# A change to a kernel

A Trainium2 kernel in raw Bass. Each change is traced through the code before it is run; then its result is given, and at the end why.

## The inputs

From the reference program:

~~~python
D_MODEL = 1024
BATCH = 1
SEQ = 256
DEPTH = 1
HEAD_DIM = 64
RMS_EPS = 1e-6
NEG_INF = -1e30
ATTN_SCALE = HEAD_DIM ** -0.5
POOL_WIDTH = 512
POOL_GROUPS = 4
POOL_GROUP_DIM = POOL_WIDTH // POOL_GROUPS
POOL_WINDOWS = (2, 4, 8, 16)
SWA_Q_HEADS = 8
SWA_KV_HEADS = 2
SWA_GROUP = SWA_Q_HEADS // SWA_KV_HEADS
SWA_WINDOW = 128
SWA_BLOCK = 128
SWA_WIDTH = SWA_Q_HEADS * HEAD_DIM
SWA_KV_WIDTH = SWA_KV_HEADS * HEAD_DIM
MOBA_HEADS = 8
MOBA_BLOCK = 256
MOBA_TOPK = 3
MOBA_Q_CHUNK = 64
MOBA_WIDTH = MOBA_HEADS * HEAD_DIM
N_BRANCH = 3
IN_SIZES = (POOL_WIDTH, POOL_WIDTH,
            SWA_WIDTH, SWA_KV_WIDTH, SWA_KV_WIDTH, SWA_WIDTH,
            MOBA_WIDTH, MOBA_WIDTH, MOBA_WIDTH, MOBA_WIDTH,
            N_BRANCH * D_MODEL)
IN_WIDTH = sum(IN_SIZES)
DEPTH_2 = 2
CHUNK = 64
LEFT_CHUNKS = 8
BAND_CHUNKS = LEFT_CHUNKS + 1
BAND = BAND_CHUNKS * CHUNK
MIX_WIDTH = D_MODEL
RWKV_WIDTH = MIX_WIDTH // 2
ATT_WIDTH = MIX_WIDTH - RWKV_WIDTH
DECAY_LORA = 64
def setup_inputs(seed=0):
    out = dict(first_inputs(seed))
    for name, value in second_inputs(seed + 1).items():
        if name != "x":
            out[name + "_2"] = value
    return out
def setup_inputs(seed=0):
    import zlib
    import numpy as np
    out = dict(_drawn_inputs(seed))
    spreads = {}
    factors = {'sink_logits': 8.0,
     'l0_a0_2': 3.565,
     'l0_k_k_2': 4.249,
     'l0_lnx_b_2': 6.618,
     'l1_pw1_b_2': 6.966,
     'l1_dw_b_2': 3.564,
     'l1_ln_b_2': 7.48,
     'l1_pw2_b_2': 4.721}
    for name, (base, spread) in spreads.items():
        noise = np.random.default_rng([zlib.crc32(name.encode()), seed]).standard_normal(out[name].shape)
        drawn = base * np.exp(spread * noise) if base else spread * noise
        out[name] = __import__('jax').numpy.asarray(drawn.astype(out[name].dtype))
    for name, factor in factors.items():
        out[name] = (out[name] * factor).astype(out[name].dtype)
    return out
~~~

## The kernel

This version passes the check below. Parts that the changes do not touch are left out, as marked.

~~~python
from contextlib import ExitStack
import math
import numpy as np
import concourse.bass as bass
from concourse import mybir
F32 = mybir.dt.float32
F32R = mybir.dt.float32r
ALU = mybir.AluOpType
ACT = mybir.ActivationFunctionType
AX_X = mybir.AxisListType.X
P = 128
T = 256
NT = T // P
DM = 1024
KC = DM // P
HD = 64
# ... lines 17 to 25 left out
SHIFTS = 4
TAP_GROUPS = 8
# ... lines 28 to 84 left out
        self.units, self.uses, self.count, self.done = [], {}, [0] * 8, {}
        self.turn = 0
    def use(self, name, bank=None):
        if bank is None:
            bank = self.turn
            self.turn ^= 1
        assert name not in self.uses
        self.uses[name] = (bank, self.count[bank])
        self.count[bank] += 1
        return name
# ... lines 95 to 97 left out
def plan():
# ... lines 99 to 107 left out
        for b, bank in enumerate(banks):
# ... lines 109 to 166 left out
    for pair in range(2):
# ... lines 168 to 201 left out
                    for b in range(4):
                        s.use(f"dn{tag}_{b}", 4 + b)
                s.unit("D", down, 256 * (i - 1), 0, f"dn{tag}_3" if i == FF_STEPS else None)
    ffn("f0", "l0_ffn_up_2", "l0_ffn_down_2")
    norm("n4")
    for i in range(4):
# ... lines 208 to 214 stand in the diff
RW_ORDER = (6, 2, 3, 0, 1, 4, 5)
DOWN = {"f0": "l0_ffn_down_2", "f1": "l1_ffn_down_2"}
UP = {"f0": "l0_ffn_up_2", "f1": "l1_ffn_up_2"}
GAIN = {"n0": "norm_g", "n2": "l0_norm_mix_2", "f0": "l0_norm_ffn_2", "n4": "l1_norm_mix_2",
        "f1": "l1_norm_ffn_2"}
def build(nc, A, consts_d, ext_d, out_d):
# ... lines 221 to 225 left out
    def mat(name):
        a = A[name]
        return a[0] if len(a.shape) == 3 else a
    def vec(name):
        a = A[name]
        return a[0] if len(a.shape) == 2 else a
    ctx = ExitStack()
    with ctx:
        def sb(name, shape, dt=F32):
            return ctx.enter_context(nc.sbuf_tensor(name, shape, dt))
        sems = {}
        def E(name):
            if name not in sems:
                sems[name] = ctx.enter_context(nc.semaphore(name))
            return sems[name]
# ... lines 241 to 247 left out
        xn = sb("xn", [P, NT, DM])
# ... lines 249 to 257 left out
        with ExitStack() as split_ctx:
            xh = split_ctx.enter_context(nc.sbuf_tensor("xh", [P, KC, T], F32R))
            xl = split_ctx.enter_context(nc.sbuf_tensor("xl", [P, KC, T], F32R))
        over = sb("over", [P, 2 * KC * T])
        NSLOT = 13
        arena = sb("arena", [P, NSLOT * 1024])
        banks = ctx.enter_context(nc.psum_tensor("banks", [P, 8, 512], F32))
# ... lines 265 to 270 left out
        def slot(n, count=1):
            return arena[:, n * 1024:(n + count) * 1024]
        def oslot(n, count=1):
            return over[:, n * 1024:(n + count) * 1024]
        def chunks(ap):
            return ap.rearrange("p (c t) -> p c t", t=T)
        def tiles(ap):
            return ap.rearrange("p (s n) -> p s n", s=NT)
        def vcol(name, i=0):
            return vt[:, VROW[name] + i:VROW[name] + i + 1]
        MS = small[:, 0:2]
        SS = small[:, 116:120]
        RSTD, RSQ, MHALF, NMAX = small[:, 2:4], small[:, 4:6], small[:, 6:8], small[:, 8:24]
        DEN, ES = small[:, 24:40], small[:, 40:56]
        HSCALE, EPSG, EPSL = small[:, 72:76], small[:, 76:77], small[:, 77:78]
# ... lines 286 to 288 left out
        hln = small[:, 56:72]
# ... lines 290 to 320 left out
        LD, aT, gT = (ap.rearrange("p c t -> p (c t)") for ap in (ytmp[:, :, :], extra_t[:, :, :], chunks(slot(6))))
        kk, rk, Lc, Pprev = spare(1, 8), spare(0, 8), spare(1, 0), spare(0, 0)
        Pc, Pinv, bonus = slot(9), LD, oslot(3)
        aTil, bTil, kTil, rTil = Pprev, kk, slot(1), slot(0)
        bHat, kHat = rk, Lc
        Bn, Kn, Vn = tiles(slot(3)), tiles(slot(10)), tiles(slot(11))
        Z = oslot(0, 2).rearrange("p (w s h d) -> p w s h d", w=2, s=NT, h=8)
        An = Z[:, 0, :, :, :].rearrange("p s h d -> p s (h d)")
        tset = [[half for pair in places for half in (pair[:, 0:512], pair[:, 512:1024])]
                for places in ((slot(2), kHat, bHat), (slot(9), oslot(2), extra_t.rearrange("p i n -> p (i n)")))]
        WT = chunks(slot(2))
        def products(g):
            return slot((7, 9, 8, 12)[g])
        def S(c):
            place = extra_t if c < 4 else over[:, 2048:3072].rearrange("p (i n) -> p i n", i=2)
            return place[:, (c % 4) // 2, (c % 2) * 256:(c % 2) * 256 + 256]
        SA = tiles(slot(4))
        YT = chunks(LD)
        centred, ysq = chunks(spare(0, 8)), chunks(spare(1, 8))
# ... lines 340 to 347 stand in the diff
            return arena[:, at:at + 8 * UCOLS].rearrange("p (j q t) -> p j q t", j=2, q=4)
        def tap_blocks(i):
            return yover[:, (i % 2) * 2048:(i % 2) * 2048 + 2048].rearrange("p (g b m) -> p g b m", g=TAP_GROUPS, m=32)
        filled = [E(f"filled{b}") for b in range(8)]
        emptied = [E(f"emptied{b}") for b in range(8)]
        def bank(name):
            return banks[:, PL.uses[name][0], :]
        def wait_full(eng, name):
            b, n = PL.uses[name]
            eng.wait_ge(filled[b], n + 1)
        def wait_empty(eng, name):
            b, n = PL.uses[name]
            eng.wait_ge(emptied[b], n + 1)
        def full(name):
            return filled[PL.uses[name][0]]
        def empty(name):
            return emptied[PL.uses[name][0]]
# ... lines 365 to 369 left out
        def head_views(a):
            kind, h = divmod(a, 8)
            hp, pair = HD * (h % 2), h // 2
# ... lines 373 to 383 left out
        def _(sp):
            sp.dma_start(cst[:, 0:P], consts_d[:, 0:P]).then_inc(E("ident_loaded"), 16)
            for s in range(NT):
                sp.dma_start(xn[:, s, :], A["x"][0, s * P:(s + 1) * P, :]).then_inc(E(f"x_loaded{s}"), 16)
            for n in range(NU):
# ... lines 389 to 391 left out
                rows, cols = {"TH": (512, 512), "N": (512, 512), "D": (256, 1024)}.get(kind, (1024, 256))
# ... lines 393 to 397 left out
            for n, (s, a, b) in enumerate(OUT_PIECES):
                sp.wait_ge(E("out_ready"), n + 1)
                sp.dma_start(out_d[0, s * P:(s + 1) * P, a:b], xn[:, s, a:b]).then_inc(E("out_stored"), 16)
            sp.wait_ge(E("out_stored"), 16 * len(OUT_PIECES))
        @block.gpsimd
        def _(pool):
            nc.gpsimd.memset(MHALF, -0.5).then_inc(E("pool_consts"), 1)
            nc.gpsimd.memset(EPSG, 64e-5).then_inc(E("pool_consts"), 1)
            nc.gpsimd.memset(EPSL, 1e-5).then_inc(E("pool_consts"), 1)
# ... lines 407 to 427 left out
            pool.dma_start(poolw, A["pool_w"][0].rearrange("g c d -> c g d")).then_inc(E("poolw_loaded"), 16)
# ... lines 429 to 439 left out
            pool.dma_start(extr[:, 0:257], A["l0_rel_bias_2"]).then_inc(E("rel_loaded"), 16)
            pool.wait_ge(E("rel_loaded"), 16)
            nc.gpsimd.tensor_copy(extr[:, 257:384], extr[:, 256:257].broadcast_to([8, 127])).then_inc(E("rel_extended"), 1)
# ... lines 443 to 459 left out
            pool.dma_start(lora[0:64, 0, :], A["l0_w2_2"]).then_inc(E("lora_loaded"), 16)
            pool.dma_start(lora[64:128, 1, :], A["l0_a2_2"]).then_inc(E("lora_loaded"), 16)
            pool.dma_start(lora[:, 2, :], A["l0_g2_2"]).then_inc(E("lora_loaded"), 16)
            wait_empty(pool, "bo0")
            wait_empty(pool, "bo1")
            for c in range(4):
                nc.gpsimd.tensor_scalar(chunks(bonus)[:, c, :], chunks(bonus)[:, c, :], vcol("l0_lnx_b_2", c), None,
                                        ALU.add).then_inc(E("bonus_shifted"), 1)
# ... lines 468 to 472 left out
            for c in range(4):
                nc.gpsimd.tensor_scalar(chunks(gT)[:, c, :], chunks(gT)[:, c, :], vcol("l0_lnx_w_2", c), None,
                                        ALU.mult).then_inc(E("gates_folded"), 1)
            rows_rstd()
            for c in range(8):
# ... lines 478 to 483 stand in the diff
                for q in range(4):
                    for r in range(SHIFTS):
# ... lines 486 to 494 stand in the diff
        @block.scalar
        def _(act):
            chain = [0]
            unit = [0]
            ysplit = [0]
            def mark(ins):
                chain[0] += 1
                ins.then_inc(E("act_steps"), 1)
            def sync():
                act.wait_ge(E("act_steps"), chain[0])
            def split(u):
# ... lines 506 to 510 left out
                nc.scalar.activation(wh[:, u % WBUFS, :], raw[:, u % RAWS, :], ACT.Copy).then_inc(E("hi_split"), 1)
# ... lines 512 to 514 left out
            def copy_out(dst, name, cols=512, scale=1.0):
# ... lines 516 to 519 left out
                nc.scalar.activation(dst, src, ACT.Copy, scale=scale).then_inc(empty(name), 1)
            def squares(residual=None, gain=False):
# ... lines 522 to 537 left out
            def split_norm(tag):
                for q in range(4):
                    wait_full(act, f"{tag}_t{q}")
                    for i in range(2):
                        k = 2 * q + i
                        nc.scalar.activation(xh[:, k, :], bank(f"{tag}_t{q}")[:, i * T:(i + 1) * T], ACT.Copy,
                                             scale=vcol(GAIN[tag], k)).then_inc(E("norm_hi"), 1)
            def silu_tanh(name, k):
# ... lines 546 to 548 left out
                nc.scalar.activation(thb[:, k % 2, 0:512], bank(name), ACT.Tanh, scale=0.5).then_inc(E("silu_tanh"), 1)
# ... lines 550 to 565 left out
            def heads_step(s, n):
                pair = s // 2
                if s % 2 == 0 and s:
                    for a in (2 * pair - 2, 2 * pair - 1):
# ... lines 570 to 572 left out
                        nc.scalar.activation(ptb[:, a % 2, :], bank(f"pt{a}")[:, 0:384], ACT.Copy).then_inc(empty(f"pt{a}"), 1)
# ... lines 574 to 580 left out
            def heads_moved(s, base, n):
                pair = (base + s) // 2
                if s % 2 == 0 and s:
                    for a in (2 * pair - 2, 2 * pair - 1):
                        wait_full(act, f"pt{a}")
                        wait_full(act, f"o{a // 2 - 1}")
                        nc.scalar.activation(ptb[:, a % 2, :], bank(f"pt{a}")[:, 0:384], ACT.Copy).then_inc(empty(f"pt{a}"), 1)
                elif s > 1:
                    wait_full(act, f"o{pair - 1}")
# ... lines 590 to 607 left out
            nc.scalar.activation(vt[:, 8:NVROWS], bank("vec1")[:, 256 + 8:256 + NVROWS], ACT.Copy)\
                .then_inc(empty("vec1"), 1)
# ... lines 610 to 619 left out
            nc.scalar.activation(omu, vt[:, b:b + 14], ACT.Copy, scale=-1.0, bias=1.0).then_inc(E("vec_cols_ready"), 1)
# ... lines 621 to 689 left out
            for n, u in enumerate(RW_ORDER):
# ... lines 691 to 702 left out
                elif n == 1:
                    for tag, dst, bias in (("z", LD, HW0), ("a", aT, HA0)):
                        for i in range(2):
                            wait_full(act, f"{tag}{i}")
                            for j in range(2):
# ... lines 708 to 710 left out
                                if j:
                                    ins.then_inc(empty(f"{tag}{i}"), 1)
# ... lines 713 to 716 left out
                elif n == 2:
# ... lines 718 to 722 left out
                    nc.scalar.activation(rk, kk, ACT.Square).then_inc(E("kk_squares"), 1)
                elif n == 3:
                    wait_full(act, "kn")
                    nc.scalar.activation(rk[:, 0:T], bank("kn")[:, 0:T], ACT.Sqrt).then_inc(empty("kn"), 1)
                elif n == 5:
                    act.wait_ge(E("prev_log"), 1)
                    nc.scalar.activation(Pc, Lc, ACT.Exp).then_inc(E("decay_exps"), 1)
                    nc.scalar.activation(Pinv, Lc, ACT.Exp, scale=-1.0).then_inc(E("decay_exps"), 1)
# ... lines 731 to 750 left out
            for pair in range(2):
                for i, (name, who) in enumerate(INVERSE):
                    for g in (2 * pair, 2 * pair + 1):
# ... lines 754 to 757 left out
                        if name == "AV":
                            wait_full(act, use)
                            tt, par = divmod(g, 2)
                            nc.scalar.activation(Z[:, 1, tt, par::2, :],
                                                 bank(use)[:, 0:256].rearrange("p (h d) -> p h d", h=4), ACT.Copy)\
                                .then_inc(empty(use), 1)
# ... lines 764 to 775 left out
            def group_squares(t):
                wait_empty(act, f"gm{t}")
                nc.scalar.activation(ysq[:, :, half(t)], centred[:, :, half(t)], ACT.Square).then_inc(E("gn_squares"), 1)
            def group_deviation(t):
                wait_full(act, f"gv{t}")
                nc.scalar.activation(group_sd[:, half(t)], bank(f"gv{t}")[:, 0:P], ACT.Sqrt, scale=1.0 / HD, bias=EPSG)\
                    .then_inc(empty(f"gv{t}"), 1)
# ... lines 783 to 788 left out
            for t in range(NT):
                act.wait_ge(E("rwkv_out"), t + 1)
                nc.scalar.activation(yh[:, 0:4, half(t)], centred[:, :, half(t)], ACT.Copy).then_inc(E("rwkv_hi"), 1)
            for _ in range(2):
                next_unit()
            def ffn(tag, k0, residual):
                split_norm(tag)
                squares(residual)
                for i in range(FF_STEPS + 1):
                    if i < FF_STEPS:
# ... lines 799 to 804 left out
                        nc.scalar.activation(ytmp[:, k % 2, :], bank(name), ACT.Relu).then_inc(empty(name), 1)
# ... lines 806 to 808 left out
                        nc.scalar.activation(yh[:, 2 * (i % 3):2 * (i % 3) + 2, :], chunks(ytmp[:, k % 2, :]),
                                             ACT.Square).then_inc(E("hidden_hi"), 1)
# ... lines 811 to 815 left out
            def taps_out(i):
                wait_full(act, f"taps{i}")
                for j in range(2):
                    c = 2 * i + j
                    nc.scalar.activation(acc[:, c, :], bank(f"taps{i}")[:, j * T:(j + 1) * T], ACT.Identity, scale=0.5,
                                         bias=vcol("l1_dw_b_2", c)).then_inc(empty(f"taps{i}") if j else E("convolved"), 1)
            for i in range(4):
                next_unit()
                if i == 3:
                    taps_out(0)
                if i:
                    act.wait_ge(E("glu"), i)
                for tag, dst, fn, scale, bias in (("pa", ytmp, ACT.Identity, 1.0, lambda c: vcol("l1_pw1_b_2", c)),
                                                  ("pb", thb, ACT.Tanh, 0.5, lambda c: hb[:, c:c + 1])):
                    if tag == "pb":
                        next_unit()
                    wait_full(act, f"{tag}{i}")
                    for j in range(2):
                        ins = nc.scalar.activation(dst[:, 0, j * T:(j + 1) * T], bank(f"{tag}{i}")[:, j * T:(j + 1) * T],
                                                   fn, scale=scale, bias=bias(2 * i + j))
                        if j:
# ... lines 837 to 864 stand in the diff
            squares("dnf1")
        @block.vector
        def _(dve):
            chain = [0]
            unit = [0]
            ysplit = [0]
            def mark(ins):
                chain[0] += 1
                ins.then_inc(E("dve_steps"), 1)
                return chain[0]
            def sync(n=None):
                dve.wait_ge(E("dve_steps"), n or chain[0])
            def split(u):
# ... lines 878 to 882 left out
                nc.vector.tensor_tensor(wl[:, u % WBUFS, :], raw[:, u % RAWS, :], wh[:, u % WBUFS, :].bitcast(F32),
                                        ALU.subtract).then_inc(E("lo_split"), 1)
# ... lines 885 to 918 left out
            def split_norm(tag, qs=range(4)):
                for q in qs:
                    xsplits[0] += 2
                    dve.wait_ge(E("norm_hi"), xsplits[0])
                    for i in range(2):
# ... lines 924 to 927 left out
                        if i:
                            ins.then_inc(empty(f"{tag}_t{q}"), 1)
                        else:
                            mark(ins)
            def silu(name, k):
                dve.wait_ge(E("silu_tanh"), k + 1)
                nc.vector.scalar_tensor_tensor(out=sz[k // 2][:, 2 * (k % 2):2 * (k % 2) + 2, :],
                                               in0=chunks(thb[:, k % 2, 0:512]), scalar=1.0, in1=chunks(bank(name)),
                                               op0=ALU.add, op1=ALU.mult).then_inc(empty(name), 1)
            def split_y(chunk, n):
# ... lines 938 to 940 left out
                nc.vector.tensor_tensor(yl[:, chunk:chunk + n, :], chunks(ytmp[:, k % 2, 0:n * T]),
                                        yh[:, chunk:chunk + n, :].bitcast(F32), ALU.subtract).then_inc(E("y_lo"), 1)
            def scores(a):
# ... lines 944 to 949 left out
                if a < 16:
                    mask = const("mask_swa" if a < 8 else "mask_causal")
                    nc.vector.scalar_tensor_tensor(out=buf, in0=src[:, 0:384], scalar=SCALE, in1=mask, op0=ALU.mult,
                                                   op1=ALU.add).then_inc(empty(f"sc{a}"), 1)
                else:
# ... lines 955 to 957 left out
                    nc.vector.scalar_tensor_tensor(out=buf[:, P:384], in0=src[:, P:384], scalar=SCALE,
                                                   in1=b[:, T - 1::-1], op0=ALU.mult, op1=ALU.add)\
                        .then_inc(empty(f"sc{a}"), 1)
# ... lines 961 to 982 left out
            def heads_out(s, base):
                pair = (base + s) // 2 - 1
                if base == 0:
                    k = ysplit[0]
                    wait_full(dve, f"o{pair}")
                    nc.vector.scalar_tensor_tensor(out=ytmp[:, k % 2, 0:T], in0=bank(f"o{pair}")[:, 0:T], scalar=0.5,
                                                   in1=sz[1 + pair // 4][:, pair % 4, :], op0=ALU.mult, op1=ALU.mult)\
                        .then_inc(empty(f"o{pair}"), 1)
# ... lines 991 to 1229 left out
            for pair in range(2):
                for i, (name, who) in enumerate(INVERSE):
                    for g in (2 * pair, 2 * pair + 1):
# ... lines 1233 to 1254 left out
                        elif name == "ZZ":
                            tt, par = divmod(g, 2)
                            wait_empty(dve, f"Z1_{g}")
                            nc.vector.tensor_tensor(Z[:, :, tt, par::2, :].rearrange("p w h d -> p h w d"),
                                                    bank(use).rearrange("p (h w d) -> p h w d", h=4, w=2),
                                                    ts[0].rearrange("p (h w d) -> p h w d", h=4, w=2), ALU.add)\
                                .then_inc(empty(use), 1)
                    if name == "GD":
                        for g in (2 * pair, 2 * pair + 1):
# ... lines 1264 to 1266 left out
                            nc.vector.tensor_tensor(four(ts[4]), four(ts[0]), idb, ALU.add).then_inc(E("series_begun"), 1)
# ... lines 1268 to 1275 left out
            for c in range(NCH):
# ... lines 1277 to 1284 left out
                for par in range(2):
                    use = f"sa{'eo'[par]}{c}"
                    wait_full(dve, use)
                    nc.vector.tensor_tensor(heads_of(SA[pb:pb + C, tt, :])[:, par::2, :], heads_of(bank(use)[pb:pb + C, 0:T]),
                                            Z[pb:pb + C, 1, tt, par::2, :], ALU.add).then_inc(empty(use), 1)
                upto = const("upinc32").rearrange("p (o t) -> p o t", o=1).broadcast_to([P, 2, P])
                for par in range(2):
# ... lines 1292 to 1294 left out
                    nc.vector.tensor_tensor(products(2 * tt + par)[:, at:at + T].rearrange("p (h t) -> p h t", h=2),
                                            bank(use)[:, 0:T].rearrange("p (h t) -> p h t", h=2), upto, ALU.mult)\
                        .then_inc(empty(use), 1)
                if c < NCH - 1:
                    wait_full(dve, f"st{c}")
                    sync()
                    nc.vector.tensor_tensor(S(c + 1), bank(f"st{c}")[:, 0:T], decayed, ALU.add).then_inc(empty(f"st{c}"), 1)
            def half(ap, t):
                return chunks(ap)[:, :, t * P:(t + 1) * P]
            def centre(t):
                wait_full(dve, f"gm{t}")
                wait_empty(dve, f"y{t}")
                nc.vector.scalar_tensor_tensor(out=centred[:, :, t * P:(t + 1) * P], in0=bank(f"gm{t}").rearrange("p (c t) -> p c t", c=4),
                                               scalar=-1.0 / HD, in1=half(LD, t), op0=ALU.mult, op1=ALU.add)\
                    .then_inc(empty(f"gm{t}"), 1)
# ... lines 1310 to 1313 left out
            def normalize(t):
# ... lines 1315 to 1317 left out
                nc.vector.tensor_tensor(y, y, bank(f"gv_b{t}").rearrange("p (c t) -> p c t", c=4), ALU.mult)\
                    .then_inc(empty(f"gv_b{t}"), 1)
            def gate_and_shift(t):
# ... lines 1321 to 1324 left out
                nc.vector.tensor_tensor(y, y, half(bonus, t), ALU.add).then_inc(E("rwkv_out"), 1)
# ... lines 1326 to 1362 left out
            def ffn_add(tag, s, c):
                name = f"dn{tag}_{2 * s + c}"
                wait_full(dve, name)
                nc.vector.scalar_tensor_tensor(out=xn[:, s, 512 * c:512 * c + 512], in0=bank(name),
                                               scalar=RSQ[:, s:s + 1], in1=xn[:, s, 512 * c:512 * c + 512],
                                               op0=ALU.mult, op1=ALU.add).then_inc(empty(name), 1)
# ... lines 1369 to 1373 left out
            def glu(i):
                wait_empty(dve, f"pa{i}")
                wait_empty(dve, f"pb{i}")
                nc.vector.scalar_tensor_tensor(out=upad[:, 2 * i:2 * i + 2, PAD:PAD + T], in0=chunks(thb[:, 0, 0:512]),
                                               scalar=1.0, in1=chunks(ytmp[:, 0, :]), op0=ALU.add, op1=ALU.mult)\
                    .then_inc(E("glu"), 1)
            def build_taps(i):
                if i >= 2:
                    wait_full(dve, f"taps{i - 2}")
                weights = dwt[:, :].rearrange("p (g b o) -> p g b o", g=TAP_GROUPS, o=1)[:, :, 8 * i:8 * i + 8, :]
                eye = const("eye32").rearrange("p (a b m) -> p a b m", a=1, b=1)
                nc.vector.tensor_tensor(tap_blocks(i), eye.broadcast_to([P, TAP_GROUPS, 8, 32]),
                                        weights.broadcast_to([P, TAP_GROUPS, 8, 32]), ALU.mult)\
                    .then_inc(E("taps_built"), 1)
            for i in range(4):
                next_unit()
# ... lines 1390 to 1431 stand in the diff
            dve.wait_ge(E("gain_loaded"), 32)
            def scale_out(t, a, b):
                nc.vector.scalar_tensor_tensor(out=xn[:, t, a:b], in0=xn[:, t, a:b], scalar=RSTD[:, t:t + 1],
                                               in1=gfin[:, a:b], op0=ALU.mult, op1=ALU.mult).then_inc(E("out_ready"), 1)
            ffn_add("f1", 0, 0), ffn_add("f1", 0, 1)
            mean_squares(0).then_inc(E("mean_square"), 1)
            ffn_add("f1", 1, 0), ffn_add("f1", 1, 1)
            rstd_of(0)
            scale_out(0, 0, DM)
            mean_squares(1).then_inc(E("mean_square"), 1)
            rstd_of(1)
            scale_out(1, 0, DM // 2)
            scale_out(1, DM // 2, DM)
        @block.tensor
        def _(pe):
            mm = nc.tensor.matmul
            seen = [0] * 8
            unit = [0]
            def take(name):
                b, n = PL.uses[name]
                assert n == seen[b], name
                seen[b] += 1
                if n:
                    pe.wait_ge(emptied[b], n)
                return bank(name)
            def give(ins, name):
                ins.then_inc(full(name), 1)
            def wait_chunk(source, k):
# ... lines 1460 to 1466 stand in the diff
                mm(out, hh, mh, start=start, stop=False)
                mm(out, hh, ml, start=False, stop=False)
                return mm(out, hl, mh, start=False, stop=stop)
            def arrived(u):
                assert u == unit[0], (u, unit)
                unit[0] += 1
                pe.wait_ge(E("hi_split"), u + 1)
                pe.wait_ge(E("lo_split"), u + 1)
            def w_views(u, cols):
                return (wh[:, u % WBUFS, :].rearrange("p (j n) -> p j n", n=cols),
                        wl[:, u % WBUFS, :].rearrange("p (j n) -> p j n", n=cols))
            def t_unit(name, source=None, halves=False):
# ... lines 1479 to 1481 left out
                out = take(name)
# ... lines 1483 to 1573 left out
            def heads_step(s, base, n):
                first = (base + s) // 2 * 2
# ... lines 1576 to 1709 left out
            for n, u in enumerate(RW_ORDER):
                t_unit(f"rw{u}", None if n else "n2")
                if n == 1:
                    pe.wait_ge(E("lora_loaded"), 48)
                    pe.wait_ge(E("xw_tanh"), 1)
                    for i in range(2):
                        outs = [take(f"z{i}"), take(f"a{i}")]
                        for j in range(2):
                            c = 2 * i + j
                            last = [mm(out[:, j * T:(j + 1) * T], lora[rows, m, c * P:(c + 1) * P], xwa[rows, :],
# ... lines 1720 to 1832 left out
            def both_parities(one, n=4):
                for p in range(n):
                    last = [one(p, par) for par in range(2)]
# ... lines 1836 to 1933 left out
            def ffn(tag, k0):
                for i in range(FF_STEPS + 1):
# ... lines 1936 to 1944 left out
                    for s in range(NT):
                        for c in range(2):
# ... lines 1947 to 1950 left out
                            for k in range(2):
                                cs, rs = slice(512 * c, 512 * c + 512), slice(s * P, (s + 1) * P)
                                ins = three(banks[:, b, :], yh[:, buf + k, rs], yl[:, buf + k, rs], h[:, k, cs], l[:, k, cs],
                                            j == 0 and k == 0, j == FF_STEPS - 1 and k == 1)
                            if j == FF_STEPS - 1:
                                give(ins, f"dn{tag}_{2 * s + c}")
                    if j < FF_STEPS - 1:
                        ins.then_inc(E("unit_summed"), 1)
            ffn("f0", 0)
            norm_transposes("n4")
# ... lines 1961 to 1998 stand in the diff
def kernel(**inputs):
    import concourse.bacc as bacc
    from concourse.bass_utils import run_bass_kernel_spmd
    nc = bacc.Bacc("TRN2", target_bir_lowering=False, num_devices=1)
    arrays, A = {}, {}
    for name, value in inputs.items():
        a = np.ascontiguousarray(value)
        arrays[f"in_{name}"] = a
        A[name] = nc.dram_tensor(f"in_{name}", a.shape, mybir.dt.from_np(a.dtype), kind="ExternalInput").ap()
# ... lines 2008 to 2011 left out
    build(nc, A, consts_d, ext_d, out_d)
    return run_bass_kernel_spmd(nc, [arrays], core_ids=[0]).results[0]["out"]
~~~

## The check

Each version is built for the chip and then run in the instruction-level simulator with its race detector on. The run must end, and the outputs must be finite and agree with the reference within bounds. A version can fail by a data race, a semaphore race, a deadlock, NaN or inf, wrong values, a read of memory that it has not written, or a refusal by the build. The simulator fills memory that was never written with NaN and refuses most reads of bytes that still belong to an earlier tile.

## Change 1, to the kernel above

~~~diff
--- before.py
+++ after.py
@@ -208,7 +208,8 @@
         s.unit("T", "l1_pw1_2", 0, 256 * i, s.use(f"pa{i}"))
         s.unit("T", "l1_pw1_2", 0, DM + 256 * i, s.use(f"pb{i}"))
         s.use(f"taps{i}", 4 + i)
-    s.use("lnm"), s.use("lnv")
+    s.use("taps3b", 4)
+    s.use("lnc"), s.use("lnm"), s.use("lnv")
     proj_out("pw", "l1_pw2_2")
     ffn("f1", "l1_ffn_up_2", "l1_ffn_down_2")
     return s
@@ -340,8 +341,11 @@
         group_sd = thb[:, 1, 0:T]
         acc = chunks(slot(0, 2))
         upad = arena[:, 2048:2048 + 8 * UCOLS].rearrange("p (c t) -> p c t", t=UCOLS)
-        lnsq = chunks(slot(5, 2))
-        lnsd = slot(7)[:, T:2 * T]
+        lnsq = chunks(slot(8, 2))
+        ln_sums, ln_sq_sums = arena[:, 7424:7936], arena[:, 7936:7936 + T]
+        ln_shift = arena[:, 10240:10240 + T]
+        ln_late = chunks(arena[:, 10496:10496 + 4 * T])
+        lnsd, ln_mean_sq, ln_rest = (arena[:, 11520 + i * T:11520 + (i + 1) * T] for i in range(3))
         pw2b = yover[:, 4096:5120]
         def shifted(i):
             at = 5120 + (i % 3) * 8 * UCOLS
@@ -478,6 +482,9 @@
                 nc.gpsimd.memset(upad[:, c, 0:PAD], 0.0).then_inc(E("pad_zeroed"), 1)
                 nc.gpsimd.memset(upad[:, c, PAD + T:UCOLS], 0.0).then_inc(E("pad_zeroed"), 1)
             for i in range(4):
+                if i == 1:
+                    pool.dma_start(pw2b, bass.AP(tensor=A["l1_pw2_b_2"].tensor, offset=0, ap=[[0, P], [1, DM]]))\
+                        .then_inc(E("pw2b_loaded"), 16)
                 pool.wait_ge(E("glu"), i + 1)
                 if i >= 3:
                     wait_full(pool, f"taps{i - 3}")
@@ -486,9 +493,18 @@
                         pool.dma_start(shifted(i)[32 * r:32 * r + 32, :, q, 0:UCOLS - SHIFTS],
                                        upad[32 * q:32 * q + 32, 2 * i:2 * i + 2, r:r + UCOLS - SHIFTS])\
                             .then_inc(E(f"rows_shifted{i % 3}"), 16)
-            pool.dma_start(pw2b, bass.AP(tensor=A["l1_pw2_b_2"].tensor, offset=0, ap=[[0, P], [1, DM]]))\
-                .then_inc(E("pw2b_loaded"), 16)
-            pool.wait_ge(E("ln_lo"), 4)
+            pool.wait_ge(E("ln_rest"), 1)
+            rest2 = ln_rest.rearrange("p (o t) -> p o t", o=1).broadcast_to([P, 2, T])
+            for k in range(2, 4):
+                if k == 2:
+                    wait_empty(pool, "taps2")
+                else:
+                    wait_empty(pool, "taps3"), wait_empty(pool, "taps3b")
+                pool.wait_ge(E("ln_squares"), 3 if k == 2 else 5)
+                wait_full(pool, "lnm")
+                nc.gpsimd.tensor_tensor(acc[:, 2 * k:2 * k + 2, :], acc[:, 2 * k:2 * k + 2, :], rest2, ALU.subtract)\
+                    .then_inc(E("ln_late_centred"), 1)
+            pool.wait_ge(E("ln_lo"), 5)
             pool.dma_start(gfin, bass.AP(tensor=A["final_norm_2"].tensor, offset=0, ap=[[0, P], [1, DM]]))\
                 .then_inc(E("gain_loaded"), 16)
             rows_rstd()
@@ -837,28 +853,47 @@
                             ins.then_inc(empty(f"{tag}{i}"), 1)
                         else:
                             mark(ins)
-            for i in range(1, 4):
-                taps_out(i)
-            for k in range(4):
-                if k == 3:
-                    wait_empty(act, "lnm")
-                else:
-                    act.wait_ge(E("ln_centred"), k + 1)
-                nc.scalar.activation(lnsq[:, 2 * k:2 * k + 2, :], acc[:, 2 * k:2 * k + 2, :], ACT.Square)\
+            taps_out(1)
+            wait_full(act, "lnc")
+            nc.scalar.activation(ln_shift, bank("lnc")[:, 0:T], ACT.Copy, scale=2.0 / DM).then_inc(empty("lnc"), 1)
+            mark(nc.scalar.activation(NMAX[:, 0:1], EPSL, ACT.Sqrt))
+            def ln_square(first, n):
+                nc.scalar.activation(lnsq[:, first:first + n, :], acc[:, first:first + n, :], ACT.Square)\
                     .then_inc(E("ln_squares"), 1)
-            wait_full(act, "lnv")
-            nc.scalar.activation(lnsd, bank("lnv")[:, 0:T], ACT.Sqrt, scale=1.0 / DM, bias=EPSL).then_inc(empty("lnv"), 1)
-            def ln_tanh(k):
-                act.wait_ge(E("ln_divided"), k + 1)
-                for c in (2 * k, 2 * k + 1):
-                    nc.scalar.activation(lnsq[:, c, :], acc[:, c, :], ACT.Tanh, scale=hln[:, c:c + 1],
-                                         bias=hln[:, 8 + c:9 + c]).then_inc(E("ln_tanh"), 1)
-            def ln_hi(k):
-                act.wait_ge(E("ln_silu"), k + 1)
-                nc.scalar.activation(xh[:, 2 * k:2 * k + 2, :], lnsq[:, 2 * k:2 * k + 2, :], ACT.Copy, scale=0.5)\
+            for k in range(2):
+                act.wait_ge(E("ln_centred"), k + 1)
+                ln_square(2 * k, 2)
+            wait_empty(act, "taps2")
+            ln_square(4, 2)
+            wait_empty(act, "taps3")
+            ln_square(6, 1)
+            wait_empty(act, "taps3b")
+            ln_square(7, 1)
+            wait_full(act, "lnm")
+            nc.scalar.activation(ln_mean_sq, bank("lnm")[:, 0:T], ACT.Square, scale=1.0 / DM).then_inc(E("ln_mean_sq"), 1)
+            nc.scalar.activation(ln_rest, bank("lnm")[:, 0:T], ACT.Copy, scale=1.0 / DM).then_inc(E("ln_rest"), 1)
+            wait_empty(act, "lnv")
+            nc.scalar.activation(lnsd, lnsd, ACT.Sqrt, bias=EPSL).then_inc(E("ln_deviation"), 1)
+            def ln_tanh(c):
+                act.wait_ge(E("ln_divided"), c // 2 + 1)
+                nc.scalar.activation(lnsq[:, c, :], acc[:, c, :], ACT.Tanh, scale=hln[:, c:c + 1],
+                                     bias=hln[:, 8 + c:9 + c]).then_inc(E("ln_tanh"), 1)
+            def ln_affine(c):
+                act.wait_ge(E("ln_tanh"), c + 1)
+                nc.scalar.activation(acc[:, c, :], acc[:, c, :], ACT.Identity, scale=vcol("l1_ln_w_2", c),
+                                     bias=vcol("l1_ln_b_2", c)).then_inc(E("ln_affine"), 1)
+            def ln_hi(n, first, count):
+                act.wait_ge(E("ln_silu"), n + 1)
+                nc.scalar.activation(xh[:, first:first + count, :], lnsq[:, first:first + count, :], ACT.Copy, scale=0.5)\
                     .then_inc(E("ln_hi"), 1)
-            ln_tanh(0), ln_tanh(1), ln_hi(0), ln_hi(1)
-            ln_tanh(2), ln_tanh(3), ln_hi(2), ln_hi(3)
+            ln_tanh(0), ln_tanh(1)
+            ln_hi(0, 0, 1), ln_hi(1, 1, 1)
+            ln_tanh(2), ln_tanh(3), ln_affine(2), ln_affine(3)
+            ln_hi(2, 2, 2)
+            ln_tanh(4), ln_tanh(5), ln_affine(4), ln_affine(5)
+            ln_hi(3, 4, 2)
+            ln_tanh(6), ln_tanh(7), ln_affine(6), ln_affine(7)
+            ln_hi(4, 6, 2)
             for _ in range(4):
                 next_unit()
             ffn("f1", FF_STEPS, "pw")
@@ -1390,42 +1425,99 @@
                 next_unit()
                 glu(i)
                 build_taps(i)
-            wait_full(dve, "lnm")
             def on_pairs(col):
                 return col.rearrange("p (o t) -> p o t", o=1).broadcast_to([P, 2, T])
-            for k in range(4):
-                ins = nc.vector.scalar_tensor_tensor(out=acc[:, 2 * k:2 * k + 2, :], in0=on_pairs(bank("lnm")[:, 0:T]),
-                                                     scalar=-1.0 / DM, in1=acc[:, 2 * k:2 * k + 2, :], op0=ALU.mult,
-                                                     op1=ALU.add)
-                ins.then_inc(empty("lnm") if k == 3 else E("ln_centred"), 1)
-            wait_empty(dve, "lnv")
-            dve.wait_ge(E("ln_centred"), 3)
-            wait_empty(dve, "lnm")
+            def pair(k):
+                return acc[:, 2 * k:2 * k + 2, :]
+            def two_halves(ap):
+                mark(nc.vector.tensor_tensor(ap[:, 0:T], ap[:, 0:T], ap[:, T:2 * T], ALU.add))
+            dve.wait_ge(E("pw2b_loaded"), 16)
+            for s in range(NT):
+                mark(nc.vector.tensor_tensor(xn[:, s, :], xn[:, s, :], pw2b, ALU.add))
+            wait_empty(dve, "taps0"), wait_empty(dve, "taps1")
+            wait_full(dve, "taps1")
+            mark(nc.vector.tensor_tensor(chunks(ln_sums), pair(0), pair(1), ALU.add))
+            sync()
+            nc.vector.tensor_tensor(ln_sums[:, 0:T], ln_sums[:, 0:T], ln_sums[:, T:2 * T], ALU.add).then_inc(E("ln_early_sum"), 1)
+            wait_empty(dve, "lnc")
+            for k in range(2):
+                nc.vector.tensor_tensor(pair(k), pair(k), on_pairs(ln_shift), ALU.subtract).then_inc(E("ln_centred"), 1)
+            wait_full(dve, "taps2")
+            for c in range(4):
+                ins = nc.vector.tensor_scalar(ln_late[:, c, :], ln_shift, vcol("l1_dw_b_2", 4 + c), None, ALU.subtract)
+                mark(ins)
+            sync()
+            def late_out(use, first, n):
+                wait_full(dve, use)
+                nc.vector.scalar_tensor_tensor(out=acc[:, first:first + n, :], in0=chunks(bank(use)[:, 0:n * T]), scalar=0.5,
+                                               in1=ln_late[:, first - 4:first - 4 + n, :], op0=ALU.mult, op1=ALU.subtract)\
+                    .then_inc(empty(use), 1)
+            late_out("taps2", 4, 2)
+            wait_empty(dve, "taps2")
+            nc.vector.tensor_tensor(ln_sums[:, T:2 * T], acc[:, 4, :], acc[:, 5, :], ALU.add).then_inc(E("ln_late_sum"), 1)
+            sq_sums = lnsq[:, 0:2, :]
+            for k in (1, 2):
+                dve.wait_ge(E("ln_squares"), k + 1)
+                if k == 2:
+                    sync()
+                mark(nc.vector.tensor_tensor(sq_sums, sq_sums, lnsq[:, 2 * k:2 * k + 2, :], ALU.add))
+            sync()
+            nc.vector.tensor_tensor(ln_sq_sums, lnsq[:, 0, :], lnsq[:, 1, :], ALU.add).then_inc(E("ln_square_sum"), 1)
+            late_out("taps3", 6, 1)
+            late_out("taps3b", 7, 1)
+            def centre(k):
+                nc.vector.scalar_tensor_tensor(out=pair(k), in0=on_pairs(bank("lnm")[:, 0:T]), scalar=-1.0 / DM, in1=pair(k),
+                                               op0=ALU.mult, op1=ALU.add).then_inc(E("ln_centred"), 1)
+            wait_full(dve, "lnm")
+            dve.wait_ge(E("ln_squares"), 2)
+            centre(0)
+            wait_full(dve, "lnv")
+            dve.wait_ge(E("ln_mean_sq"), 1)
+            nc.vector.scalar_tensor_tensor(out=lnsd, in0=bank("lnv")[:, 0:T], scalar=1.0 / DM, in1=ln_mean_sq, op0=ALU.mult,
+                                           op1=ALU.subtract).then_inc(empty("lnv"), 1)
+            dve.wait_ge(E("ln_rest"), 1)
+            nc.vector.scalar_tensor_tensor(out=pair(1), in0=on_pairs(bank("lnm")[:, 0:T]), scalar=-1.0 / DM, in1=pair(1),
+                                           op0=ALU.mult, op1=ALU.add).then_inc(empty("lnm"), 1)
+            dve.wait_ge(E("ln_deviation"), 1)
             mark(nc.vector.reciprocal(lnsd, lnsd))
             sync()
             def ln_divide(k):
-                nc.vector.tensor_tensor(acc[:, 2 * k:2 * k + 2, :], acc[:, 2 * k:2 * k + 2, :], on_pairs(lnsd), ALU.mult)\
-                    .then_inc(E("ln_divided"), 1)
-            def ln_silu(k):
-                dve.wait_ge(E("ln_tanh"), 2 * k + 2)
-                for c in (2 * k, 2 * k + 1):
-                    mark(nc.vector.tensor_scalar(acc[:, c, :], acc[:, c, :], vcol("l1_ln_w_2", c), vcol("l1_ln_b_2", c),
-                                                 ALU.mult, ALU.add))
-                sync()
-                nc.vector.scalar_tensor_tensor(out=lnsq[:, 2 * k:2 * k + 2, :], in0=lnsq[:, 2 * k:2 * k + 2, :], scalar=1.0,
-                                               in1=acc[:, 2 * k:2 * k + 2, :], op0=ALU.add, op1=ALU.mult)\
+                if k == 0:
+                    dve.wait_ge(E("ln_centred"), 3)
+                elif k == 1:
+                    wait_empty(dve, "lnm")
+                else:
+                    dve.wait_ge(E("ln_late_centred"), k - 1)
+                nc.vector.tensor_tensor(pair(k), pair(k), on_pairs(lnsd), ALU.mult).then_inc(E("ln_divided"), 1)
+            def ln_affine(c):
+                dve.wait_ge(E("ln_tanh"), c + 1)
+                mark(nc.vector.tensor_scalar(acc[:, c, :], acc[:, c, :], vcol("l1_ln_w_2", c), vcol("l1_ln_b_2", c),
+                                             ALU.mult, ALU.add))
+            def ln_silu(first, n):
+                nc.vector.scalar_tensor_tensor(out=lnsq[:, first:first + n, :], in0=lnsq[:, first:first + n, :], scalar=1.0,
+                                               in1=acc[:, first:first + n, :], op0=ALU.add, op1=ALU.mult)\
                     .then_inc(E("ln_silu"), 1)
-            def ln_lo(k):
-                dve.wait_ge(E("ln_hi"), k + 1)
-                nc.vector.scalar_tensor_tensor(out=xl[:, 2 * k:2 * k + 2, :], in0=lnsq[:, 2 * k:2 * k + 2, :], scalar=0.5,
-                                               in1=xh[:, 2 * k:2 * k + 2, :].bitcast(F32), op0=ALU.mult,
+            def ln_lo(n, first, count):
+                dve.wait_ge(E("ln_hi"), n + 1)
+                nc.vector.scalar_tensor_tensor(out=xl[:, first:first + count, :], in0=lnsq[:, first:first + count, :], scalar=0.5,
+                                               in1=xh[:, first:first + count, :].bitcast(F32), op0=ALU.mult,
                                                op1=ALU.subtract).then_inc(E("ln_lo"), 1)
-            ln_divide(0), ln_divide(1), ln_silu(0), ln_silu(1), ln_lo(0), ln_lo(1)
-            ln_divide(2), ln_divide(3), ln_silu(2), ln_silu(3), ln_lo(2), ln_lo(3)
-            dve.wait_ge(E("pw2b_loaded"), 16)
-            for s in range(NT):
-                mark(nc.vector.tensor_tensor(xn[:, s, :], xn[:, s, :], pw2b, ALU.add))
-            sync()
+            def ln_pair(k):
+                dve.wait_ge(E("ln_affine"), 2 * k)
+                ln_silu(2 * k, 2)
+            ln_divide(0)
+            ln_affine(0), sync(), ln_silu(0, 1)
+            ln_affine(1), sync(), ln_silu(1, 1)
+            ln_divide(1)
+            ln_lo(0, 0, 1), ln_lo(1, 1, 1)
+            ln_divide(2)
+            ln_pair(1)
+            ln_lo(2, 2, 2)
+            ln_divide(3)
+            ln_pair(2)
+            ln_lo(3, 4, 2)
+            ln_pair(3)
+            ln_lo(4, 6, 2)
             add_residual("pw", norm="f1")
             split_norm("f1", (2, 3))
             ffn("f1", FF_STEPS)
@@ -1460,7 +1552,7 @@
                 if source == "merged":
                     pe.wait_ge(E("merged_lo"), k + 1)
                 elif source == "ln":
-                    pe.wait_ge(E("ln_lo"), k // 2 + 1)
+                    pe.wait_ge(E("ln_lo"), (1, 2, 3, 3, 4, 4, 5, 5)[k])
                 elif source:
                     wait_empty(pe, f"{source}_t{k // 2}")
             def three(out, hh, hl, mh, ml, start, stop):
@@ -1961,38 +2053,47 @@
             def conv_taps(i):
                 pe.wait_ge(E("taps_built"), i + 1)
                 pe.wait_ge(E(f"rows_shifted{i % 3}"), 256 * (i // 3 + 1))
-                out = take(f"taps{i}")
                 for j in range(2):
-                    for g in range(TAP_GROUPS):
-                        for q in range(4):
-                            ins = mm(out[32 * q:32 * q + 32, j * T:(j + 1) * T], tap_blocks(i)[:, g, 4 * j + q, :],
-                                     shifted(i)[:, j, q, SHIFTS * g:SHIFTS * g + T], start=g == 0, stop=g == TAP_GROUPS - 1)
-                give(ins, f"taps{i}")
+                    conv_half(i, j, f"taps{i}", not j, j)
+            def conv_half(i, j, use, first, last):
+                out = take(use) if first else bank(use)
+                cols = slice(0, T) if first else slice(T, 2 * T)
+                for g in range(TAP_GROUPS):
+                    for q in range(4):
+                        ins = mm(out[32 * q:32 * q + 32, cols], tap_blocks(i)[:, g, 4 * j + q, :],
+                                 shifted(i)[:, j, q, SHIFTS * g:SHIFTS * g + T], start=g == 0, stop=g == TAP_GROUPS - 1)
+                if last:
+                    give(ins, use)
             for i in range(4):
                 t_unit(f"pa{i}", None if i else "n4")
                 t_unit(f"pb{i}")
                 if i == 2:
                     conv_taps(0)
             conv_taps(1)
-            conv_taps(2)
             ones = const("ones")
-            out = take("lnm")
-            def channel_sums(first, end):
-                for c in range(first, end):
-                    if c % 2:
-                        wait_empty(pe, f"taps{c // 2}")
-                    else:
-                        pe.wait_ge(E("convolved"), c // 2 + 1)
-                    ins = mm(out[:, 0:T], ones, acc[:, c, :], start=c == 0, stop=c == 7)
-                return ins
-            channel_sums(0, 6)
-            conv_taps(3)
-            give(channel_sums(6, 8), "lnm")
-            out = take("lnv")
-            for c in range(8):
-                pe.wait_ge(E("ln_squares"), c // 2 + 1)
-                ins = mm(out[:, 0:T], ones, lnsq[:, c, :], start=c == 0, stop=c == 7)
-            give(ins, "lnv")
+            pe.wait_ge(E("taps_built"), 3)
+            pe.wait_ge(E("rows_shifted2"), 256)
+            conv_half(2, 0, "taps2", True, False)
+            pe.wait_ge(E("ln_early_sum"), 1)
+            give(mm(take("lnc")[:, 0:T], ones, ln_sums[:, 0:T], start=True, stop=True), "lnc")
+            conv_half(2, 1, "taps2", False, True)
+            pe.wait_ge(E("taps_built"), 4)
+            pe.wait_ge(E("rows_shifted0"), 512)
+            conv_half(3, 0, "taps3", True, True)
+            sums, squares = take("lnm")[:, 0:T], take("lnv")[:, 0:T]
+            pe.wait_ge(E("ln_late_sum"), 1)
+            mm(sums, ones, ln_sums[:, T:2 * T], start=True, stop=False)
+            pe.wait_ge(E("ln_square_sum"), 1)
+            mm(squares, ones, ln_sq_sums, start=True, stop=False)
+            conv_half(3, 1, "taps3b", True, True)
+            wait_empty(pe, "taps3")
+            mm(sums, ones, acc[:, 6, :], start=False, stop=False)
+            pe.wait_ge(E("ln_squares"), 4)
+            mm(squares, ones, lnsq[:, 6, :], start=False, stop=False)
+            wait_empty(pe, "taps3b")
+            give(mm(sums, ones, acc[:, 7, :], start=False, stop=True), "lnm")
+            pe.wait_ge(E("ln_squares"), 5)
+            give(mm(squares, ones, lnsq[:, 7, :], start=False, stop=True), "lnv")
             proj_out("pw", xh, xl, "ln", norm="f1")
             ffn("f1", FF_STEPS)
 _OUT = ((1, T, DM), "float32")
~~~

### Trace

1. Hunks, in order.
- Plan: adds use `taps3b` on bank 4 and `lnc` on the turning banks 0/1, before `lnm`, `lnv`.
- Views: `lnsq` moves to slots 8-9; new `ln_sums`, `ln_sq_sums`, `ln_shift`, `ln_late`, `lnsd`, `ln_mean_sq`, `ln_rest` in `arena`.
- Pool: the `pw2b` DMA moves to trip i=1.
- Pool: subtracts `rest2` from `acc` chunks 4-7; `ln_lo` wait becomes 5.
- ACT: evacuates `taps0`, `taps1` only; reads `lnc`, `lnm`; new squares, tanh, affine, hi order.
- DVE: early bias add, sums, `late_out`, variance as a difference, new order.
- PE: `wait_chunk` table for `ln_lo`.
- PE: `conv_half`, matmuls into `lnc`, `lnm`, `lnv`.

2. Layout, in float columns of `arena`. `lnsq` 8192-10240; `ln_sums` 7424-7936; `ln_sq_sums` 7936-8192; `ln_shift` 10240-10496; `ln_late` 10496-11520; `lnsd` 11520, `ln_mean_sq` 11776, `ln_rest` 12032-12288. These are disjoint. `shifted(i)` starts at `5120 + (i % 3) * 8 * UCOLS`. The line defining `UCOLS` is left out. The tap read `SHIFTS * g + T` reaches 284, below `UCOLS - SHIFTS`, so `UCOLS` is at least 288; `upad` ending by 5120 caps it at 384. With 288, each buffer has 2304 columns: buffer 0 (i=0,3) 5120-7424, buffer 1 (i=1) 7424-9728, buffer 2 (i=2) 9728-12032. The value 7424 matches the start of `ln_sums`, so 288 is carried as the working value.

3. Buffer 1 reuse. It holds `ln_sums`, `ln_sq_sums` and `lnsq` chunks 0-5 (to 9728). Its last reader is `conv_taps(1)`. DVE has `wait_full(dve, "taps1")` before writing `ln_sums`. ACT waits for the same in `taps_out(1)` before any square. Both writers follow the matmuls.

4. Buffer 2 reuse. It holds `lnsq` chunks 6-7 (9728-10240), `ln_shift`, `ln_late`, `lnsd`, `ln_mean_sq`. `ln_late` is written after `wait_full(dve, "taps2")`; chunks 6-7 after `wait_empty(act, "taps3")`, later still. `ln_shift` is written by ACT after `wait_full(act, "lnc")`, and PE gives `lnc` between `conv_half(2, 0, ...)` and `conv_half(2, 1, ...)`. Does that write hit bytes the second half still reads? The view is `p (j q t)` with j=2, q=4: j=0 covers 9728-10880, j=1 covers 10880-12032. `ln_shift` at 10240-10496 lies in j=0. The Trainium skill, "PSUM — Partial Sum Buffer", states that matmuls start and complete in program order, so the `lnc` increment follows all j=0 reads. The j=1 bytes are untouched until `taps2` is full.

5. Banks. Eight pa/pb uses leave the turn unchanged; `lnc` and `lnv` share one of banks 0/1 (with `pa3`), `lnm` takes the other (with `pb3`). PE takes `pa3`, `pb3`, `lnc`, `lnm`, `lnv` in plan order, and on bank 4 `taps0` then `taps3b`, satisfying `assert n == seen[b]`. The open groups `sums` (bank of `lnm`), `squares` (bank of `lnv`) and `taps3b` (bank 4) lie in three different banks, so no `start=True` clears another open group. `taps2` halves share bank 6, and the first group is complete before the second starts. Each use is emptied once: `taps0/1` and `lnc` by ACT, `taps2`, `taps3`, `taps3b`, `lnv`, `lnm` by DVE.

6. Early sum. `taps_out(i)` writes chunk 2i signalling `convolved`, chunk 2i+1 signalling empty. DVE now waits only `wait_empty(dve, "taps0"), wait_empty(dve, "taps1")`; the `convolved` waits went away with `channel_sums`. Are chunks 0 and 2 covered? The same PSUM page states that the ScalarE queue is strict FIFO and that attached increments fire on completion; the j=1 activation follows j=0 on ACT, so its increment stands behind the j=0 write. The same reading covers pairs such as `pa`, where the first half is only marked. This access has no increment of its own in the wait, which is noted for the last step.

7. Two readers of bank `lnm`. ACT reads it twice after `wait_full(act, "lnm")`: the Square into `ln_mean_sq` (`ln_mean_sq` +1), then the Copy into `ln_rest` (`ln_rest` +1). DVE runs `wait_full(dve, "lnm")`, `dve.wait_ge(E("ln_squares"), 2)`, then `centre(0)`, which reads `on_pairs(bank("lnm")[:, 0:T])`. Does anything order `centre(0)` against the ACT reads? `ln_squares` >= 2 covers only the first two squares, long before. The waits `ln_mean_sq` >= 1 and `ln_rest` >= 1 come after `centre(0)` in DVE's stream. On ACT, the only `ln_centred` waits are for 1 and 2; `centre(0)` is increment 3, and ACT does not wait for it before its reads. ACT reaches its reads after `ln_square(7, 1)`, released by `taps3b` empty; `lnm` fills one matmul after the same event. So DVE and ACT read the same bank, all four quadrants, at about the same time with no edge between them. The PSUM page states that two engines on one bank and quadrant collide, ScalarE read against VectorE read included, with wrong data for the readers. This is a PSUM bank conflict. The second DVE read, for `pair(1)`, sits behind `ln_rest` >= 1 and is ordered; the `lnv` and `lnc` banks each have one reader.

8. Counts and cycles. `ln_squares`: 1,2 (pairs 0,1), 3 (chunks 4-5), 4, 5. DVE k=1 waits 2, k=2 waits 3; PE waits 4, 5; Pool waits 3, 5. PE `ln_late_sum` needs `taps2` only; `ln_square_sum` needs square 3, which needs `taps2` empty, all before `late_out("taps3")`. ACT `wait_empty(act, "lnv")` precedes the Sqrt; DVE empties `lnv` after `ln_mean_sq`. `ln_lo` reaches 5, matching the table (1,2,3,3,4,4,5,5) and Pool. `ln_pair(k)` waits `ln_affine` 2,4,6; ACT gives 2 after chunks 2-3, 4, 6. `ln_divide(2)` needs Pool's first subtract, which needs only `ln_rest`. The interleaving `ln_hi(2)` ← `ln_pair(1)` ← affine 2,3 ← `ln_divide(1)` runs without a cycle.

9. Pool subtract. It rewrites chunks 4-7 after `ln_rest`, `lnm` full (PE reads of chunks 6, 7 done; chunks 4, 5 were summed before `ln_late_sum`) and the squares. All operands are SBUF. `ln_rest` at 12032 is written before that read.

10. Values. `lnc` sums 512 channels, and `2.0 / DM` gives their mean. Late chunks: 0.5·psum − (shift − bias), correct. Chunks 0-3 sum to zero after the shift, so `lnm` over chunks 4-7 divided by DM is the remaining mean; variance is `lnv`/DM minus its square, well conditioned after the shift.

11. `pw2b` at `yover` 4096-5120 lies above `tap_blocks` (0-4096). It is loaded after `glu` >= 1; the definition of `yover` and its earlier users are left out. The early write to `xn` follows `glu(3)`, hence the `n4` transposes.

12. Weighing. No build refusal, cycle or value fault shows in the printed lines. The unordered reads of step 7 are missing an edge on every schedule, and both engines are released together. The chunk 0 and 2 reads of step 6 come earlier but rest on ACT queue order; were they flagged, the class would be the same. The forecast is a data race, the ACT and DVE reads of bank `lnm`.

Verdict before the run: it fails with a data race (chance of passing: 38 in 100).

### Result

The version failed with a data race.

~~~text
PsumBankConflict: PSUM bank conflict (core 0): DVE READ(banks) and the earlier Activation READ(banks) both use PSUM bank 0, partitions 0-31, and nothing orders them: the earlier instruction is Activation instruction #447 and engine DVE is only synchronized with Activation instructions through #444.
Prior Instruction I-1491 : ACT Activation out=[dt.float32@arena_set+12032:[[13312, 128], [1, 256]]] in=[dt.float32@banks_set:[[4096, 128], [1, 256]], 0, 0.0009765625, 0] func=ActivationFunctionType.Copy  update:S[ln_rest]++1
Current Instruction I-3066 : DVE TensorScalarPtr wait:S[ln_squares]>=2 out=[dt.float32@arena_set:[[13312, 128], [1, 512]]] in=[dt.float32@banks_set:[[4096, 128], [0, 2], [1, 256]], -0.0009765625, dt.float32@arena_set:[[13312, 128], [1, 512]]] op0=AluOpType.mult reverse0=False op1=AluOpType.add reverse1=False apply_transpose=False is_tensor_scalar_addr=False is_scalar_tensor_tensor=True is_tensor_tensor_scan=False negate_second_output=False  update:S[ln_centred]++1
~~~

## Trying a fix

Step 7 found this fault. The prior instruction is the ACT Copy into `ln_rest` (#447, arena 12032), the current one `centre(0)`, waiting on `ln_squares` >= 2. Both read bank 0, `lnm`. The repair must put the wait for `ln_rest` in front of `centre(0)`.

~~~diff
--- before.py
+++ after.py
@@ -1471,4 +1471,5 @@
             wait_full(dve, "lnm")
             dve.wait_ge(E("ln_squares"), 2)
+            dve.wait_ge(E("ln_rest"), 1)
             centre(0)
             wait_full(dve, "lnv")
~~~

The `ln_rest` increment comes with the second ACT read of the bank, and the first stands ahead of it in ACT's queue, so both DVE reads follow both. No cycle arises: ACT's reads need only `lnm` full and earlier squares, none of which needs `centre(0)`. No count changes. Steps 8 to 10 find the later counts and values sound. The remaining risk is a hidden fault in the reordered tail or in left-out lines that reuse its buffers. Chance of passing: 85 in 100.

The patched version passed the check.

The run confirms that `ln_rest` >= 1 before `centre(0)` closes the reported conflict, and that no fault behind it shows in the check; the patched version was not run on a chip. The patch cures the fault, since it orders both DVE reads of bank `lnm` after both ACT reads. It gives up the overlap of `centre(0)` with those reads. The later `dve.wait_ge(E("ln_rest"), 1)` is now redundant. The try's "must" is too strong: any edge that orders `centre(0)` against both ACT reads removes this conflict, in either direction.

## Why change 1 failed

The rule that decides the case is in the message, and the Trainium skill, "PSUM — Partial Sum Buffer", agrees: two engines may not access one bank × quadrant with nothing that orders the two accesses, reads included. In the kernel before the change, only DVE read the use `lnm`.

By that page a chip is harmed whenever the two reads overlap: status 1004 and mostly wrong read data (not run).

The trace in hindsight. Step 7 decided it, by the true cause; the message names the second ACT read. Step 1 lists `lnsd` among the new views; it stood in slot 7 before and only moved. Step 8 has two false claims. "which needs only `ln_rest`": Pool also waits for `taps2` empty, `ln_squares` >= 3 and `lnm` full. "`ln_late_sum` needs `taps2` only": DVE first passes the waits on `taps0`, `taps1`, `pw2b_loaded` and `wait_empty(dve, "lnc")`. Step 2 puts 284 "below `UCOLS - SHIFTS`", but with its 288 the two are equal; the bound needs "at most". Step 6 says that DVE waits "only" for `taps0` and `taps1` empty; `pw2b_loaded` and `wait_full(dve, "taps1")` stand there too. Step 7 speaks of "the `lnv` and `lnc` banks", which by step 5 are one bank: each use has one reader, ACT for `lnc` and DVE for `lnv`. None of these affects the outcome.

Step 6's doubt: the patched version keeps those waits without `convolved`, so the checker accepts them; that settles nothing about the chip. Steps 2 to 4 rested on an inferred `UCOLS` of 288, and step 11 on the left-out `yover`; the patched version keeps those placements.

To carry over. When a change lets a second engine access a PSUM bank, check that semaphores order each access of one engine to a bank × quadrant against each access of the other, reads against reads included. A shared wait on the bank being full releases both readers and orders neither against the other.
